# A change to a kernel

A Trainium2 kernel in raw Bass. Each change is traced through the code before it is run; then its result is given, and at the end why.

## The inputs

From the reference program:

~~~python
D_MODEL = 1024
BATCH = 1
SEQ = 256
DEPTH = 2
GRID_W = 64
CTX_LEN = 256
N_EVEN = (DEPTH + 1) // 2
N_ODD = DEPTH // 2
D_FF = 4 * D_MODEL
N_MOD = 6
EPS = 1e-6
F32 = jnp.float32
MLA_HEADS = 8
MLA_NOPE = 64
MLA_ROPE = 32
MLA_V = 64
MLA_QK = MLA_NOPE + MLA_ROPE
MLA_Q_RANK = 3 * D_MODEL // 8
MLA_KV_RANK = D_MODEL // 4
ROPE_THETA = 10000.0
Q_BLOCK = 128
GLA_HEADS = 4
GLA_DK = 64
GLA_DV = 128
GLA_GATE_RANK = 16
GLA_GATE_NORM = 16.0
GLA_CHUNK = 64
GDN_HEADS = 8
GDN_DK = 64
GDN_DV = 128
GDN_CONV = 3
GDN_CHUNK = 64
EVEN_SPLITS = (MLA_Q_RANK, MLA_KV_RANK, MLA_ROPE,
               GLA_HEADS * GLA_DK, GLA_HEADS * GLA_DK, GLA_HEADS * GLA_DV, GLA_HEADS * GLA_DV,
               2 * GLA_GATE_RANK)
EVEN_IN = 2240
MIX_WIDTH = MLA_HEADS * MLA_V + GLA_HEADS * GLA_DV
GDN_QKV = 2 * GDN_HEADS * GDN_DK + GDN_HEADS * GDN_DV
ODD_SPLITS = (GDN_QKV, GDN_HEADS * GDN_DV, 2 * GDN_HEADS, 2 * GDN_HEADS)
ODD_IN = 3104
GDN_WIDTH = GDN_HEADS * GDN_DV
HEAD_DIM = 64
def setup_inputs(seed=0):
    out = dict(first_inputs(seed))
    for name, value in second_inputs(seed + 1).items():
        if name != "x":
            out[name + "_2"] = value
    return out
def setup_inputs(seed=0):
    import zlib
    import numpy as np
    out = dict(_drawn_inputs(seed))
    spreads = {}
    factors = {'mla_q_norm': 8.0,
     'mla_kv_norm': 6.1,
     'gla_gate_bias': 5.291,
     'gla_o_norm': 4.798,
     'gdn_o_norm': 3.016,
     'mem_norm_2': 4.318,
     'b_gate_r_2': 42.192,
     'b_gate_i_2': 8.0,
     'sinks_2': 11.147,
     'norm_kv_2': 8.0}
    for name, (base, spread) in spreads.items():
        noise = np.random.default_rng([zlib.crc32(name.encode()), seed]).standard_normal(out[name].shape)
        drawn = base * np.exp(spread * noise) if base else spread * noise
        out[name] = jnp.asarray(drawn.astype(out[name].dtype))
    for name, factor in factors.items():
        out[name] = (out[name] * factor).astype(out[name].dtype)
    return out
~~~

## The kernel

This version passes the check below. Parts that the changes do not touch are left out, as marked.

~~~python
import numpy as np
import concourse.bass as bass
from concourse import mybir
from contextlib import ExitStack
F32 = mybir.dt.float32
F32R = mybir.dt.float32r
ALU = mybir.AluOpType
ACT = mybir.ActivationFunctionType
AX = mybir.AxisListType
P = 128
D = 1024
KB = D // P
LAT = 256
CTX = 256
T = LAT + CTX
TB = T // P
# ... lines 17 to 20 left out
MH, NOPE, ROPE, MV = 8, 64, 32, 64
# ... lines 22 to 25 left out
GFB = GH * GDK // P
C = 64
NCH = T // C
# ... lines 29 to 35 left out
NH, NDK, NDV = 8, 64, 128
QKB = NH * NDK // P
VB = NH * NDV // P
O_G = 2 * NH * NDK + NH * NDV
O_AB = O_G + NH * NDV
# ... lines 41 to 47 left out
SQH, SKH = 12, 4
# ... lines 49 to 53 left out
AHEAD = 4
TILE = KB * P
UNITS = 12
# ... lines 57 to 60 left out
        self.sem = ctx.enter_context(nc.semaphore(name))
        self.total = 0
    def take(self, n=1):
        base = self.total
# ... lines 65 to 71 left out
    same = (i[:, None] // C) == (i[None, :] // C)
# ... lines 73 to 101 left out
    half = HD // 8
# ... lines 103 to 122 left out
    at, out = 0, {}
# ... lines 124 to 137 left out
def two_block_kernel(nc, d, out):
    ctx = ExitStack()
    with ctx:
# ... lines 141 to 156 left out
        tmp = sb("tmp", [P, 2, T])
# ... lines 158 to 166 left out
        bank = [ctx.enter_context(nc.psum_tensor(f"bank{i}", [P, 512], F32)) for i in range(8)]
# ... lines 168 to 171 left out
        def vector(name):
            at, n = VCOL[name]
            return vec[:, at:at + n]
        ident, ones, ones_half = table("ident"), table("ones"), table("ones_half")
        upto = table("upto").rearrange("p (z i) -> p z i", z=2)
# ... lines 177 to 194 left out
        block_done = sig("block_done")
        evac_act, evac_dve = sig("evac_act"), sig("evac_dve")
# ... lines 197 to 200 left out
        def link(eng, ins):
            chain.total += 1
            ins.then_inc(chain.sem, 1)
            eng.wait_ge(chain.sem, chain.total)
        class Tiles:
            count = 0
            every = []
            def __init__(self, n, source, kb=KB, cols=P):
                self.n, self.source, self.kb, self.cols, self.body = n, source, kb, cols, None
                self.first = Tiles.count
                Tiles.count += n
                Tiles.every.append(self)
            def landing(self, t):
                return ring[:, (self.first + t) % RAW, 0:self.kb * self.cols].rearrange("p (k c) -> p k c", k=self.kb)
            def parts(self, t):
                s, c = (self.first + t) % AHEAD, self.cols
                return tuple((lambda k, x=x: x[:, s, k * c:(k + 1) * c]) for x in (w_hi, w_lo))
            def stationary(self, t):
                s, c = (self.first + t) % AHEAD, self.cols
                return tuple((lambda k, x=x: x[:, s, k * c:k * c + P]) for x in (w_hi, w_lo))
            def two(self, t):
                s = (self.first + t) % AHEAD
                assert s % 2 == 0
                return tuple((lambda k, x=x: x[:, s:s + 2, k * P:(k + 1) * P]) for x in (w_hi, w_lo))
            def wait(self, pe, t, body=None):
                g = self.first + t
                pe.wait_ge(lo_done[g % AHEAD].sem, after(g // AHEAD + 1, body, 1 / AHEAD))
            def done(self, t, block=UNITS - 1):
                return UNITS * (self.first + t) + block + 1
# ... lines 230 to 235 left out
        def split_hi(act, g, body=None):
            if body is None and g >= Tiles.count:
                return
            act.wait_ge(here[g % RAW].sem, after(16 * (g // RAW + 1), body, 16 / RAW))
            if g >= AHEAD:
                act.wait_ge(block_done.sem, after(UNITS * (g - AHEAD + 1), body, UNITS))
            nc.scalar.activation(w_hi[:, g % AHEAD, :], ring[:, g % RAW, :], ACT.Copy).then_inc(hi_done[g % AHEAD].sem, 1)
        def split_lo(dve, g, body=None):
            if body is None and g >= Tiles.count:
                return
            dve.wait_ge(hi_done[g % AHEAD].sem, after(g // AHEAD + 1, body, 1 / AHEAD))
            nc.vector.tensor_tensor(w_lo[:, g % AHEAD, :], ring[:, g % RAW, :], w_hi[:, g % AHEAD, :].bitcast(F32),
                                    ALU.subtract).then_inc(lo_done[g % AHEAD].sem, 1)
# ... lines 249 to 251 left out
        def cols_of(w, c0, n, kb=KB):
            return w[0:kb * P, c0:c0 + n].rearrange("(k p) c -> p k c", p=P)
# ... lines 254 to 260 left out
            def bank(self, n):
                return bank[self.first + n % self.banks]
# ... lines 263 to 269 left out
        def product(pe, dst, lhs, rhs, nk, start=True, stop=True, before=None):
# ... lines 271 to 275 left out
        def split_product(pe, dst, lhs, rhs, nk, start=True, stop=True, before=None):
            for k in range(nk):
                if before is not None:
                    before(k)
                pe.matmul(dst, lhs[0](k), rhs[0](k), start=start and k == 0, stop=False)
                pe.matmul(dst, lhs[0](k), rhs[1](k), start=False, stop=False)
                last = pe.matmul(dst, lhs[1](k), rhs[0](k), start=False, stop=stop and k == nk - 1)
            return last
        def split_products(pe, dsts, lhss, rhs, nk, ready):
            for k in range(nk):
                ready(k)
                last = [split_product(pe, dst, tuple((lambda _, x=x: x(k)) for x in lhs), tuple((lambda _, x=x: x(k)) for x in rhs),
                                      1, start=k == 0, stop=k == nk - 1) for dst, lhs in zip(dsts, lhss)]
            return last
        class Operand:
# ... lines 291 to 295 left out
            def act(self, act, k):
                nc.scalar.activation(self.view(x_hi, k), self.source(k), ACT.Copy).then_inc(xh_done.sem, 1)
# ... lines 298 to 301 left out
            def ready(self, pe, k):
                pe.wait_ge(xl_done.sem, self.base_lo + k + 1)
        def split_x(width, start=0):
            return tuple((lambda k, x=x: x[:, k, start:start + width]) for x in (x_hi, x_lo))
        class Norm:
# ... lines 307 to 310 left out
            def act_squares(self, act, ready=None):
                for k in range(0, self.nk, 2):
                    if ready is not None:
                        ready(act, k)
                    nc.scalar.activation(self.sq(k), self.src(k), ACT.Square).then_inc(sq_act.sem, 1)
            def dve_squares(self, dve, ready=None):
                for k in range(1, self.nk, 2):
                    if ready is not None:
                        ready(dve, k)
                    nc.vector.tensor_tensor(self.sq(k), self.src(k), self.src(k), ALU.mult).then_inc(sq_dve.sem, 1)
            def pe_sums(self, pe):
                for k in range(self.nk):
# ... lines 323 to 326 left out
                    last = pe.matmul(BSUM[:, 0:self.w], ones, self.sq(k), start=k == 0, stop=k == self.nk - 1)
                last.then_inc(sums_done.sem, 1)
            def act_root(self, act):
                act.wait_ge(sums_done.sem, self.sum + 1)
                nc.scalar.activation(rstd[:, 0:self.w], BSUM[:, 0:self.w], ACT.Ln, scale=1.0 / self.n,
                                     bias=eps_col).then_inc(root_done.sem, 1)
                act.wait_ge(root_done.sem, self.root + 1)
                nc.scalar.activation(rstd[:, 0:self.w], rstd[:, 0:self.w], ACT.Exp, scale=-0.5)\
# ... lines 335 to 340 stand in the diff
            def __init__(self, layer, which, width):
                self.l, self.which, self.w = layer, which, width
                self.parts = 2 if width == T else 1
                self.norm = Norm(lambda k: h[:, k, 0:width], lambda k: a[:, k, 0:width], KB, width, D)
                self.scaled, self.hi, self.lo = scaled.take(KB), xh_done.take(KB), xl_done.take(KB)
            def halves(self, k):
                for z in range(self.parts):
                    yield slice(z * LAT, (z + 1) * LAT), z, mod[:, self.l, 3 * self.which * KB + k, z:z + 1]
            def dve(self, dve):
                dve.wait_ge(gains_done.sem, 2 * self.l + self.which + 1)
                self.norm.wait(dve)
# ... lines 352 to 371 left out
            def ready(self, pe, k):
                pe.wait_ge(xl_done.sem, self.lo + k + 1)
# ... lines 374 to 376 left out
        def act_silu_c(act):
# ... lines 378 to 380 left out
            nc.scalar.activation(c_split[:, :], vec[:, 0:KB * 4 + P], ACT.Copy).then_inc(c_parts.sem, 1)
            act.wait_ge(silu_done.sem, 1)
            act.wait_ge(c_parts.sem, 1)
            nc.scalar.activation(c_view[:, :, 0:2], silu_c[:, :, :], ACT.Copy).then_inc(c_parts.sem, 1)
# ... lines 385 to 391 left out
        class Ada:
# ... lines 393 to 396 left out
            def pe_rows(self, pe, t):
                if t == 0:
                    pe.wait_ge(silu_done.sem, 2)
                self.tiles.wait(pe, 2 * t)
                self.tiles.wait(pe, 2 * t + 1)
# ... lines 402 to 408 left out
                ins.then_inc(block_done.sem, 2 * UNITS)
            def pe_turn(self, pe, t):
                pe.wait_ge(evac_act.sem, self.lin.base + t + 1)
# ... lines 412 to 487 left out
        def dve_ada(dve, turned, layer, j0, n):
            dve.wait_ge(ada_turned.sem, turned)
            bias = vector("ada_b").rearrange("p (l j) -> p l j", l=2)[:, layer, j0:j0 + n]
# ... lines 491 to 524 left out
        def pe_even_in(pe):
# ... lines 526 to 531 left out
            for n, (t, c0, m, (dst, i)) in enumerate(even_blocks):
                if n < 2:
                    continue
                t, done, inc, last = even_sync(n)
# ... lines 536 to 548 left out
        def act_even_in(act):
            for n, (t, c0, m, (dst, i)) in enumerate(even_blocks):
                t, done, inc, last = even_sync(n)
# ... lines 552 to 584 left out
        cv.at = 2 * HIDDEN
# ... lines 586 to 630 left out
        def act_mla_project(act):
# ... lines 632 to 634 left out
            for n in range(MH + TB):
                act.wait_ge(mla_mm.sem, MH + n + 1)
                src, dst = (kv_lin.bank(n)[0:NOPE, :], kT[0:NOPE, n, :]) if n < MH else (kv_lin.bank(n)[:, :], vt[:, n - MH, :])
# ... lines 638 to 668 left out
            def wait(self, eng, s, u):
                if u >= 0:
                    eng.wait_ge(s.sem, self.b[s.sem] + u + 1)
# ... lines 672 to 783 left out
            def ready(pe, i):
                hd = i * P // LAT
                if i % (LAT // P) == 0 and hd < MH:
                    pe.wait_ge(rope_done.sem, 2 + hd // 2)
                    pe.wait_ge(copied.sem, hd + 1)
                if i == 0:
                    pe.wait_ge(evac_act.sem, kv_lin.base + MH + TB)
                if i == 1:
                    pe.wait_ge(rope_done.sem, 3)
# ... lines 793 to 812 left out
        cg.at = even_at
        decay = cg(2 * GFB, T)
        qdec, kinv, kend = cg(2 * GFB, T), cg(2 * GFB, T), cg(2 * GFB, T)
        ktok = cg(2 * GFB, TB, P)
# ... lines 817 to 828 left out
        def half(x):
            return slice(x * C, (x + 1) * C)
# ... lines 831 to 933 left out
        def dve_gla(dve):
# ... lines 935 to 948 left out
            for q in range(2 * GFB):
                z = q // GFB
                for hh in range(2):
# ... lines 952 to 954 left out
                    src = bank[6 + hh][:, :].rearrange("p (t i) -> p t i", t=TB)
# ... lines 956 to 961 left out
            for q in range(2 * GFB):
                z, f = q // GFB, q % GFB
                dve.wait_ge(G["updates"], q + 1)
                for n in range(NCH - 1):
                    c = ORDER[z][n]
                    add = bank[c % 2 + 6 * (q % 2)][:, (c // 2) * P:(c // 2 + 1) * P]
# ... lines 968 to 984 left out
        class Projection:
# ... lines 986 to 995 left out
            def done(self, n):
                return n * (UNITS * self.per) + UNITS * (self.tiles.first + self.per)
# ... lines 998 to 1036 left out
        def whole(kb=KB):
# ... lines 1038 to 1053 left out
        class Mlp:
# ... lines 1055 to 1077 left out
            def act(self, act):
                for up, down, res, base in self.parts:
                    def empty(i, n, b):
# ... lines 1081 to 1083 left out
                        nc.scalar.activation(tmp[:, u, 0:self.w], up.lin.bank(u)[:, 0:self.w], ACT.Relu).then_inc(relus.sem, 1)
# ... lines 1085 to 1109 left out
        def squares_ready(total):
            def wait(eng, k):
                if k < 2:
                    eng.wait_ge(evac_dve.sem, total)
            return wait
        def pe_rest0(pe):
            pe.wait_ge(G["roots"], GH)
# ... lines 1117 to 1139 left out
        n3 = Modulated(1, 0, T)
        co = Carve()
        qf, kf = co(QKB, LAT), co(QKB, T)
        vtok, ktk = co(TB, NH * NDV), co(TB, NH * NDK)
        sg = co(VB, LAT)
        ab, la, beta = co(TB, 4 * NH), co(TB, 2 * NH), co(TB, 2 * NH)
        gsum, eg, kef, betaw = co(TB, 2 * NH), co(TB, 2 * NH), co(TB, 2 * NH), co(TB, 2 * NH)
        gend = co(NCH, 2, NH // 2)
        gsm = co(TB, 2 * NH)
        vf = co(2, T)
        co.at -= 2 * T
        BT, BA = co(2, NH, C), co(2, NH, C)
        qdc = co(2, NH // 2, P)
        first_state = co(2, NH // 2, NDV)
        BX, BXT, BY, BC = (co(2, NH, P) for _ in range(4))
        kends = BA
        def state(i, z, hp, rows=slice(0, P)):
            if i % 3 == 0:
                return first_state[rows, z, hp, :]
            if i % 3 == 1:
                return tmp[rows, z, hp * P:(hp + 1) * P]
            return mix[rows, 2 * z + hp // 2, LAT + (hp % 2) * P:LAT + (hp % 2 + 1) * P]
        def WT(z, c):
            return mix[:, 4 + 2 * z + c, LAT:T].rearrange("p (h i) -> p h i", h=NH // 2)
# ... lines 1164 to 1174 stand in the diff
        OS["mixed"] = odd_mixed.sem
        sg_lin = Linear(evac_act, VB)
        def odd_width(n):
            return LAT if n < QKB or n >= NB_CONV else T
        def odd_dst(n):
            if n < QKB:
                return qf[:, n, :]
            return kf[:, n - QKB, :] if n < 2 * QKB else vf[:, n % 2, :]
        def odd_done(n):
            return odd_tiles.done(n)
        def pe_odd_in(pe):
            def turn(n):
                j = n - 2 * QKB
                pe.wait_ge(OS["silu"], n + 1)
                if j >= 2:
                    pe.wait_ge(OS["vals"], j - 1)
# ... lines 1191 to 1202 stand in the diff
                width = odd_width(n)
# ... lines 1204 to 1246 stand in the diff
            return vector("gdn_conv_w").rearrange("p (t n) -> p t n", t=3)[:, tap, n:n + 1]
        def act_odd_in(act):
            def silu(n):
                act.wait_ge(OS["mixed"], n + 1)
                nc.scalar.activation(odd_dst(n), odd_dst(n), ACT.Silu).then_inc(OS["silu"], 1)
            def vals(j):
# ... lines 1253 to 1258 stand in the diff
                if n >= 2 * QKB + 2:
                    vals(n - 2 * QKB - 2)
                act.wait_ge(block_done.sem, odd_done(n))
                if n >= 2 * QKB + 2:
                    act.wait_ge(OS["turned"], n - 2 * QKB - 1)
# ... lines 1264 to 1302 stand in the diff
                x = odd_lin.bank(n)[:, 0:width].rearrange("p (s t) -> p s t", t=LAT)
                y = odd_dst(n).rearrange("p (s t) -> p s t", t=LAT)
                link(dve, nc.vector.scalar_tensor_tensor(out=y[:, :, 1:], in0=x[:, :, 0:LAT - 1], scalar=conv_w(0, n),
                                                         in1=y[:, :, 1:], op0=ALU.mult, op1=ALU.add))
# ... lines 1307 to 1346 stand in the diff
        TBS = ((2, 3), (3, 2), (0, 1), (1, 0))
        LEVELS = 5
        levels = table("levels").rearrange("p (z l c) -> p z l c", z=2, l=LEVELS)
        pairs = table("pairs").rearrange("p (z c) -> p z c", z=2)
        strict = table("strict").rearrange("p (z c) -> p z c", z=2)
        upto64 = table("upto64").rearrange("p (z c) -> p z c", z=2)
        eye64 = table("eye64")
        def heads(m):
            return m.rearrange("p (o c) -> p o c", o=1).broadcast_to((P, NH, C))
        def per_head(m, n=C):
            return m.rearrange("p (h o) -> p h o", o=1).broadcast_to((P, NH, n))
# ... lines 1358 to 1364 left out
        def pe_pair(pe, p):
            lat = p >= 2
            us = [(z, 2 * p + z) for z in range(2)]
            if p == 0:
                pe.wait_ge(gdn_tables.sem, 16)
                pe.wait_ge(OS["cumsd"], 2)
                pe.wait_ge(OS["ktok"], QKB)
# ... lines 1372 to 1474 left out
            if lat:
# ... lines 1476 to 1478 left out
                for b in range(4):
                    par, h2 = b // 2, b % 2
# ... lines 1481 to 1498 left out
        def act_pair(act, p):
            lat = p >= 2
            us = [(z, 2 * p + z) for z in range(2)]
            for z, u in us:
                if lat:
# ... lines 1504 to 1506 left out
                    for par in range(2):
                        for hq in range(2):
                            src = gview(z, hq).rearrange("p (h r) i -> p h r i", r=2)[half(par), :, par, :]
# ... lines 1510 to 1539 left out
        def dve_pair(dve, p):
# ... lines 1541 to 1619 left out
            for st in range(2):
# ... lines 1621 to 1632 left out
                for z, u in us:
# ... lines 1634 to 1642 left out
                    for hp in range(4):
                        add = zb(z, 2)[:, hp * P:(hp + 1) * P]
# ... lines 1645 to 1652 left out
            if lat:
                for b in range(4):
                    par, h2 = b // 2, b % 2
                    dve.wait_ge(N["o"], 4 * (p - 2) + b + 1)
                    for z in range(2):
                        t = slice(TBS[p][z] * P, (TBS[p][z] + 1) * P)
                        dst = mix[:, :, t].rearrange("p (h r) t -> p h r t", r=2)[:, 2 * h2:2 * h2 + 2, par, :]
                        src = obank(b)[:, :].rearrange("p (h z t) -> p h z t", h=2, z=2)[:, :, z, :]
# ... lines 1661 to 1677 left out
        def pool_pair(pool, p):
            lat = p >= 2
            us = [(z, 2 * p + z) for z in range(2)]
            if p == 0:
                pool.wait_ge(gdn_tables.sem, 16)
                pool.wait_ge(evac_act.sem, sg_lin.base + VB)
                pool.wait_ge(OS["cums"], 1)
                pool.wait_ge(OS["cumsd"], 2)
# ... lines 1686 to 1688 left out
            for z, u in us:
                if p >= 1:
                    pool.wait_ge(N["u"], u - 1)
                nc.gpsimd.tensor_tensor(beta_below(z), heads(strict[:, z, :]),
                                        per_head(beta[:, TBS[p][z], z * NH:(z + 1) * NH]), ALU.mult).then_inc(N["eb"], 1)
# ... lines 1694 to 1703 left out
            for z, u in us:
                tb = TBS[p][z]
                pool.wait_ge(OS["ge"], 3)
                pool.wait_ge(N["xb"], u + 1)
                pool.wait_ge(N["at"], u + 1)
                nc.gpsimd.tensor_tensor(kends[:, z], ktk[:, tb, :].rearrange("p (h c) -> p h c", h=NH),
                                        per_head(kef[:, tb, z * NH:(z + 1) * NH]), ALU.mult).then_inc(N["kend"], 1)
        OT = {n: sig("odd_out_" + n).sem for n in ("squares", "sums", "roots", "merged")}
        osq, oroot = a[:, 0:4, :], a[:, 4:8, :]
        def obuf(x, i):
            return x[:, i, :]
        def two_heads(i):
            return mix[:, 2 * i:2 * i + 2, 0:LAT]
        def as_heads(x):
            return x.rearrange("p (h t) -> p h t", h=2)
        def pe_odd_out(pe):
            for i in range(4):
# ... lines 1721 to 1726 stand in the diff
            for i in range(4):
                act.wait_ge(OT["sums"], 4 if i >= 2 else i + 1)
                nc.scalar.activation(obuf(oroot, i), bank[i][:, :], ACT.Ln, scale=1.0 / NDV, bias=eps_col)\
                    .then_inc(OT["roots"], 1)
            for i in range(4):
# ... lines 1732 to 1737 stand in the diff
                                                         in1=as_heads(obuf(oroot, i)), op0=ALU.mult, op1=ALU.mult))
                nc.vector.tensor_tensor(two_heads(i), two_heads(i), sg[:, 2 * i:2 * i + 2, :], ALU.mult)\
                    .then_inc(OT["merged"], 1)
        odd_x = Operand(lambda k: mix[:, k, 0:LAT], KB, slice(0, LAT))
        odd_out = Projection(lambda n, r: dyn(d["gdn_w_out"][0], n * P), whole(), KB, LAT, split_x(LAT), evac_dve)
        odd_res = Residual(odd_out, 1, 0)
        mlp1 = Mlp(1, LAT)
        final = Norm(lambda k: h[:, k, 0:LAT], lambda k: a[:, k, 0:LAT], KB, LAT, D)
        def pe_layer1(pe):
            n3.norm.pe_sums(pe)
# ... lines 1748 to 1773 left out
        def dve_layer1(dve):
# ... lines 1775 to 1787 left out
            final.wait(dve)
# ... lines 1789 to 1800 left out
        ca.at = F2B * LAT
# ... lines 1802 to 1805 left out
        ca.at = HIDDEN
# ... lines 1807 to 1814 left out
        B = {n: sig("b2_" + n) for n in b2_names}
# ... lines 1816 to 1839 left out
            def ready(self, pe, k):
                self.x.ready(pe, k)
# ... lines 1842 to 1868 left out
            def ready(self, eng, k):
                eng.wait_ge(B["post"].sem, self.base + k + 1)
        class Blocks:
# ... lines 1872 to 1898 left out
            def done(self, n):
                m = len(self.blocks)
                return self.tiles.done(n) if n < m else self.tiles.done(m, 0 if n + 1 < self.n else 2 * UNITS - 1)
# ... lines 1902 to 1986 left out
        for hd in range(SQH):
            kv, par = hd // (SQH // SKH), hd % 2
# ... lines 1989 to 2049 left out
        def act_second(act):
# ... lines 2051 to 2054 left out
            for n in range(LB):
                act.wait_ge(block_done.sem, in_a.done(n))
                nc.scalar.activation(xc[:, n, :], in_a.lin.bank(n)[:, 0:LAT], ACT.Identity, scale=cw[:, 3, n:n + 1],
                                     bias=vector("conv_b_2")[:, n:n + 1]).then_inc(B["scaled"].sem, 1)
# ... lines 2059 to 2072 left out
            for j, (dst, name) in enumerate(((gr, "b_gate_r_2"), (gi, "b_gate_i_2"))):
                for n in range(LB):
                    act.wait_ge(B["gate_mm"].sem, LB * j + n + 1)
                    nc.scalar.activation(dst[:, n, :], gate_lin.bank(LB * j + n)[:, 0:LAT], ACT.Sigmoid,
                                         bias=vector(name)[:, n:n + 1]).then_inc(evac_act.sem, 1)
# ... lines 2078 to 2111 left out
        def dve_second(dve):
# ... lines 2113 to 2141 left out
            dve.wait_ge(evac_act.sem, gate_lin.base + 2 * LB)
# ... lines 2143 to 2173 left out
        def sp_end(sp):
            for k in range(0, KB, 4):
                sp.wait_ge(B["post"].sem, ffn_b.post.base + k + 4)
                sp.dma_start(out[:, k:k + 4, :], h[:, k:k + 4, 0:LAT]).then_inc(stored.sem, 16)
            sp.wait_ge(stored.sem, 32)
        stored = sig("stored")
        def sp_tiles(sp, g):
            def load(t, source, loop=None):
# ... lines 2182 to 2185 left out
                if at >= RAW:
                    sp.wait_ge(lo_done[(at - RAW) % AHEAD].sem, after((at - RAW) // AHEAD + 1, loop, 1 / AHEAD))
                sp.dma_start(dst, source).then_inc(here[at % RAW].sem, 16)
            if g.body is None:
                for t in range(g.n):
                    if g is ada_a_tiles and t == RAW:
                        sp.dma_start(h[:, :, :], d["xt"]).then_inc(loaded.sem, 16)
                        sp.dma_start(tab[:, 0:TURN_AT + TURN_SIZES[0]], d["tab"]).then_inc(loaded.sem, 16)
                    load(t, g.source(t))
            else:
                with sp.Fori(0, g.n // g.body) as i:
# ... lines 2197 to 2201 left out
            if k < 2:
                eng.wait_ge(loaded.sem, 16 * SMALL)
        block = ctx.enter_context(nc.Block())
        @block.sync
        def _(sp):
            sp.dma_start(vec[:, :], d["vec"]).then_inc(vec_here.sem, 16)
            for group in Tiles.every:
# ... lines 2209 to 2215 stand in the diff
                    sp.wait_ge(scaled.sem, n3.scaled + KB)
                    sp.dma_start(h[:, :, LAT:T], d["memt"]).then_inc(B["mem"].sem, 16)
                    sp.wait_ge(N["oc"], 8)
                    sp.dma_start(turn(2), d["tab2"]).then_inc(B["mem"].sem, 16)
                    for z, name in enumerate(("w_gate_r_2", "w_gate_i_2")):
                        sp.dma_start(w_gates[z], d[name][0].rearrange("h i j -> i h j")).then_inc(B["gate_w"].sem, 16)
                sp_tiles(sp, group)
            sp_end(sp)
        @block.gpsimd
        def _(pool):
# ... lines 2226 to 2229 left out
        def _(act):
            act_silu_c(act)
            for g in range(AHEAD):
                split_hi(act, g)
# ... lines 2234 to 2247 left out
        def _(dve):
# ... lines 2249 to 2254 left out
            norm_q.dve_squares(dve, lambda e, k: e.wait_ge(evac_act.sem, even_lin.base + 5))
# ... lines 2256 to 2263 left out
        def _(pe):
# ... lines 2265 to 2282 left out
def laid_out(inputs):
# ... lines 2284 to 2305 left out
    up, bias = np.asarray(inputs["gla_gate_up"])[0], np.asarray(inputs["gla_gate_bias"])[0]
    at = TCOL["mla_rope"][0]
# ... lines 2308 to 2323 left out
~~~

## The check

Each version is built for the chip and then run in the instruction-level simulator with its race detector on. The run must end, and the outputs must be finite and agree with the reference within bounds. A version can fail by a data race, a semaphore race, a deadlock, NaN or inf, wrong values, a read of memory that it has not written, or a refusal by the build. The simulator fills memory that was never written with NaN and refuses most reads of bytes that still belong to an earlier tile.

## Change 1, to the kernel above

~~~diff
--- before.py
+++ after.py
@@ -335,6 +335,8 @@
                     .then_inc(rstd_done.sem, 1)
             def wait(self, eng):
                 eng.wait_ge(rstd_done.sem, self.rstd + 1)
+        def root_table():
+            nc.scalar.preload_act_table_set("natural_log_exp_and_others")
         scaled = sig("scaled")
         eps_col = vec[:, NVEC - 1:NVEC]
         class Modulated:
@@ -1164,11 +1166,12 @@
         U = a[:, 0:4, :].rearrange("p k t -> p (k t)").rearrange("p (z h v) -> p z h v", z=2, h=NH)
         QKT = a[:, 4:8, :].rearrange("p k t -> p (k t)").rearrange("p (z h i) -> p z h i", z=2, h=NH)
         odd_names = ("gates_in", "scaled", "silu", "turned", "vals", "sq", "sums", "logs", "roots", "normed", "kturn", "ktok",
-                     "sp", "gates", "cums", "cumsd", "ge")
+                     "sp", "gates", "cums", "cumsd", "ge", "ab_rows", "ab_turned", "gate_silu")
         OS = {n: sig("odd_" + n).sem for n in odd_names}
         w_odd = d["gdn_w_in"][0]
+        AB_KB = KB // 2
+        ab_tiles = Tiles(2, lambda t: cols_of(w_odd[t * AB_KB * P:(t + 1) * AB_KB * P, :], O_AB, 4 * NH, kb=AB_KB), AB_KB, 4 * NH)
         odd_tiles = Tiles(O_AB // P, lambda t: cols_of(w_odd, P * t, P))
-        ab_tiles = Tiles(2, lambda t: cols_of(w_odd, O_AB + 2 * NH * t, 2 * NH), KB, 2 * NH)
         NB_CONV = 2 * QKB + VB
         odd_mixed = sig("odd_mixed")
         odd_lin = Linear(odd_mixed, NB_CONV)
@@ -1191,12 +1194,56 @@
                 for tb in range(TB):
                     ins = pe.transpose(bank[2 + j % 2][:, tb * P:(tb + 1) * P], vf[:, n % 2, tb * P:(tb + 1) * P], ident)
                 ins.then_inc(OS["turned"], 1)
+            def add_up(i):
+                n = NORM_ORDER[i]
+                pe.wait_ge(OS["sq"], i + 1)
+                if i == 2:
+                    pe.wait_ge(OS["vals"], VB)
+                if i >= 4:
+                    pe.wait_ge(OS["logs"], i - 3)
+                pe.matmul(sum_bank(i)[:, 0:odd_width(n)], ones_half, odd_sq(n), start=True, stop=True).then_inc(OS["sums"], 1)
+            def key_turn(f):
+                pe.wait_ge(OS["normed"], f + 1)
+                if f >= 2:
+                    pe.wait_ge(OS["ktok"], f - 1)
+                for tb in range(TB):
+                    ins = pe.transpose(bank[6 + f % 2][:, tb * P:(tb + 1) * P], kf[:, f, tb * P:(tb + 1) * P], ident)
+                ins.then_inc(OS["kturn"], 1)
+            def ab_turn():
+                pe.wait_ge(OS["ab_rows"], 1)
+                for tb in range(TB):
+                    ins = pe.transpose(bank[7][:, tb * 32:(tb + 1) * 32], ab_rows[:, tb * P:(tb + 1) * P], ident[0:32, 0:32])
+                ins.then_inc(OS["ab_turned"], 1)
+            def cumulate():
+                pe.wait_ge(OS["gates"], 1)
+                for tb in range(TB):
+                    for z in range(2):
+                        pe.matmul(bank[7][:, tb * 16 + z * NH:tb * 16 + (z + 1) * NH], upto[:, z, :],
+                                  la[:, tb, z * NH:(z + 1) * NH], start=True, stop=True)
+                    pe.matmul(bank[7][:, 64 + tb * 16:64 + (tb + 1) * 16], ones_half, la[:, tb, :], start=True, stop=True)
+                for c in range(NCH):
+                    at = (c % 2) * 64 + (c // 2) * 16
+                    ins = pe.matmul(bank[6][:, at:at + 16], ones[half(c % 2), :], la[half(c % 2), c // 2, :],
+                                    start=True, stop=True)
+                ins.then_inc(OS["cums"], 1)
+            for n in range(2):
+                ab_tiles.wait(pe, n)
             for n in range(2):
                 odd_tiles.wait(pe, n)
                 odd_lin.free(pe, n)
-            for ins in split_products(pe, [odd_lin.bank(n)[:, 0:odd_width(n)] for n in range(2)],
-                                      [odd_tiles.parts(n) for n in range(2)], split_x(LAT), KB, lambda k: n3.ready(pe, k)):
-                ins.then_inc(block_done.sem, UNITS)
+            for k in range(KB):
+                n3.ready(pe, k)
+                w, x = ab_tiles.stationary(k // AB_KB), split_x(T)
+                ins = split_product(pe, bank[6][:, :], [lambda _, w=w[i]: w(k % AB_KB) for i in range(2)],
+                                    [lambda _, x=x[i]: x(k) for i in range(2)], 1, start=k == 0, stop=k == KB - 1)
+                if k % AB_KB == AB_KB - 1:
+                    ins.then_inc(block_done.sem, UNITS)
+                for n in range(2):
+                    w, x = odd_tiles.parts(n), split_x(odd_width(n))
+                    ins = split_product(pe, odd_lin.bank(n)[:, 0:odd_width(n)], [lambda _, w=w[i]: w(k) for i in range(2)],
+                                        [lambda _, x=x[i]: x(k) for i in range(2)], 1, start=k == 0, stop=k == KB - 1)
+                    if k == KB - 1:
+                        ins.then_inc(block_done.sem, UNITS)
             for n in range(2, NB_CONV + VB):
                 lin, i = (odd_lin, n) if n < NB_CONV else (sg_lin, n - NB_CONV)
                 odd_tiles.wait(pe, n)
@@ -1204,43 +1251,20 @@
                 lin.free(pe, i)
                 split_product(pe, lin.bank(i)[:, 0:width], odd_tiles.parts(n), split_x(width), KB)\
                     .then_inc(block_done.sem, UNITS)
+                if n == 3:
+                    ab_turn()
+                if n == 8:
+                    cumulate()
                 if 2 * QKB < n <= NB_CONV:
                     turn(n - 1)
-            for z in range(2):
-                ab_tiles.wait(pe, z)
-                for tb in range(TB):
-                    ins = split_product(pe, bank[6][:, tb * 32 + z * 16:tb * 32 + (z + 1) * 16], split_x(P, tb * P),
-                                        ab_tiles.parts(z), KB)
-                ins.then_inc(block_done.sem, UNITS)
-            for n in range(2 * QKB):
-                pe.wait_ge(OS["sq"], n + 1)
-                if n == 0:
-                    pe.wait_ge(OS["vals"], VB)
-                if n >= 4:
-                    pe.wait_ge(OS["logs"], n - 3)
-                width = odd_width(n)
-                pe.matmul(bank[(2, 3, 4, 5)[n % 4]][:, 0:width], ones_half, odd_sq(n), start=True, stop=True)\
-                    .then_inc(OS["sums"], 1)
-            pe.wait_ge(OS["gates"], 1)
-            pe.wait_ge(evac_act.sem, sg_lin.base + VB)
-            for tb in range(TB):
-                for z in range(2):
-                    pe.matmul(bank[7][:, tb * 16 + z * NH:tb * 16 + (z + 1) * NH], upto[:, z, :], la[:, tb, z * NH:(z + 1) * NH],
-                              start=True, stop=True)
-                pe.matmul(bank[7][:, 64 + tb * 16:64 + (tb + 1) * 16], ones_half, la[:, tb, :], start=True, stop=True)
-            for c in range(NCH):
-                ins = pe.matmul(bank[c % 2][:, (c // 2) * 16:(c // 2 + 1) * 16], ones[half(c % 2), :], la[half(c % 2), c // 2, :],
-                                start=True, stop=True)
-            ins.then_inc(OS["cums"], 1)
-            for f in range(QKB):
-                pe.wait_ge(OS["normed"], QKB + f + 1)
-                if f == 0:
-                    pe.wait_ge(OS["logs"], 2 * QKB)
-                if f >= 2:
-                    pe.wait_ge(OS["ktok"], f - 1)
-                for tb in range(TB):
-                    ins = pe.transpose(bank[2 + f % 2][:, tb * P:(tb + 1) * P], kf[:, f, tb * P:(tb + 1) * P], ident)
-                ins.then_inc(OS["kturn"], 1)
+                if n >= NB_CONV:
+                    add_up(i)
+                if i >= 4 and n >= NB_CONV:
+                    key_turn(i - 4)
+        NORM_ORDER = list(range(QKB, 2 * QKB)) + list(range(QKB))
+        ab_rows = tmp[0:32, 0, :]
+        def sum_bank(i):
+            return bank[(4, 5, 2, 3)[i % 4]]
         def odd_sq(n):
             return mix[:, n, 0:odd_width(n)]
         def conv_w(tap, n):
@@ -1253,6 +1277,34 @@
                 act.wait_ge(OS["turned"], j + 1)
                 nc.scalar.activation(vtok[:, :, j * P:(j + 1) * P], bank[2 + j % 2][:, :].rearrange("p (t f) -> p t f", t=TB),
                                      ACT.Copy).then_inc(OS["vals"], 1)
+            def gate_logs():
+                act.wait_ge(OS["gates_in"], 1)
+                nc.scalar.activation(gsm[:, :, :], ab[:, :, 0:16], ACT.Abs).then_inc(OS["sp"], 1)
+                act.wait_ge(OS["sp"], 1)
+                nc.scalar.activation(gsm[:, :, :], gsm[:, :, :], ACT.Exp, scale=-1.0).then_inc(OS["sp"], 1)
+                nc.scalar.activation(beta[:, :, :], ab[:, :, 16:32], ACT.Exp, scale=-1.0)
+                nc.scalar.activation(eg[:, 0, :], vector("gdn_a_log"), ACT.Exp)
+                act.wait_ge(OS["sp"], 2)
+                nc.scalar.activation(gsm[:, :, :], gsm[:, :, :], ACT.Ln, bias=1.0).then_inc(OS["sp"], 1)
+            def decays():
+                act.wait_ge(OS["cumsd"], 1)
+                nc.scalar.activation(eg[:, :, :], gsum[:, :, :], ACT.Exp).then_inc(OS["ge"], 1)
+                nc.scalar.activation(kef[:, :, :], kef[:, :, :], ACT.Exp).then_inc(OS["ge"], 1)
+                nc.scalar.activation(gend[:, :, :, :], gend[:, :, :, :], ACT.Exp).then_inc(OS["ge"], 1)
+            def root(i):
+                n = NORM_ORDER[i]
+                act.wait_ge(OS["sums"], i + 1)
+                nc.scalar.activation(odd_sq(n), sum_bank(i)[:, 0:odd_width(n)], ACT.Ln, bias=eps_col).then_inc(OS["logs"], 1)
+                act.wait_ge(OS["logs"], i + 1)
+                nc.scalar.activation(odd_sq(n), odd_sq(n), ACT.Exp, scale=-0.5).then_inc(OS["roots"], 1)
+            def key_copy(f):
+                act.wait_ge(OS["kturn"], f + 1)
+                nc.scalar.activation(ktk[:, :, f * P:(f + 1) * P], bank[6 + f % 2][:, :].rearrange("p (t f) -> p t f", t=TB),
+                                     ACT.Copy).then_inc(OS["ktok"], 1)
+            act.wait_ge(block_done.sem, ab_tiles.done(1))
+            nc.scalar.activation(ab_rows, bank[6][0:32, :], ACT.Copy).then_inc(OS["ab_rows"], 1)
+            for t in range(2):
+                split_hi(act, ab_tiles.first + t + AHEAD)
             for n in range(NB_CONV):
                 if n >= 1:
                     silu(n - 1)
@@ -1264,39 +1316,63 @@
                 nc.scalar.activation(odd_dst(n), odd_lin.bank(n)[:, 0:odd_width(n)], ACT.Copy, scale=conv_w(1, n))\
                     .then_inc(OS["scaled"], 1)
                 split_hi(act, odd_tiles.first + n + AHEAD)
+                if n == 5:
+                    root_table()
+                    gate_logs()
             silu(NB_CONV - 1)
+            root_table()
             for i in range(VB):
                 act.wait_ge(block_done.sem, odd_done(NB_CONV + i))
-                nc.scalar.activation(sg[:, i, :], sg_lin.bank(i)[:, 0:LAT], ACT.Silu).then_inc(evac_act.sem, 1)
+                nc.scalar.activation(sg[:, i, :], sg_lin.bank(i)[:, 0:LAT], ACT.Copy).then_inc(evac_act.sem, 1)
                 split_hi(act, odd_tiles.first + NB_CONV + i + AHEAD)
                 if i < 2:
                     vals(VB - 2 + i)
-            for z in range(2):
-                split_hi(act, ab_tiles.first + z + AHEAD)
-            act.wait_ge(OS["gates_in"], 1)
-            nc.scalar.activation(gsm[:, :, :], ab[:, :, 0:16], ACT.Abs).then_inc(OS["sp"], 1)
-            act.wait_ge(OS["sp"], 1)
-            nc.scalar.activation(gsm[:, :, :], gsm[:, :, :], ACT.Exp, scale=-1.0).then_inc(OS["sp"], 1)
-            nc.scalar.activation(beta[:, :, :], ab[:, :, 16:32], ACT.Exp, scale=-1.0)
-            nc.scalar.activation(eg[:, 0, :], vector("gdn_a_log"), ACT.Exp)
-            act.wait_ge(OS["sp"], 2)
-            nc.scalar.activation(gsm[:, :, :], gsm[:, :, :], ACT.Ln, bias=1.0).then_inc(OS["sp"], 1)
-            for n in range(2 * QKB):
-                act.wait_ge(OS["sums"], n + 1)
-                nc.scalar.activation(odd_sq(n), bank[(2, 3, 4, 5)[n % 4]][:, 0:odd_width(n)], ACT.Ln, bias=eps_col)\
-                    .then_inc(OS["logs"], 1)
-            for n in range(2 * QKB):
-                act.wait_ge(OS["logs"], n + 1)
-                nc.scalar.activation(odd_sq(n), odd_sq(n), ACT.Exp, scale=-0.5).then_inc(OS["roots"], 1)
-            act.wait_ge(OS["cumsd"], 1)
-            nc.scalar.activation(eg[:, :, :], gsum[:, :, :], ACT.Exp).then_inc(OS["ge"], 1)
-            nc.scalar.activation(kef[:, :, :], kef[:, :, :], ACT.Exp).then_inc(OS["ge"], 1)
-            nc.scalar.activation(gend[:, :, :, :], gend[:, :, :, :], ACT.Exp).then_inc(OS["ge"], 1)
-            for f in range(QKB):
-                act.wait_ge(OS["kturn"], f + 1)
-                nc.scalar.activation(ktk[:, :, f * P:(f + 1) * P], bank[2 + f % 2][:, :].rearrange("p (t f) -> p t f", t=TB),
-                                     ACT.Copy).then_inc(OS["ktok"], 1)
+                if i == 0:
+                    decays()
+                else:
+                    root(i - 1)
+                if i >= 5:
+                    key_copy(i - 5)
+            root(VB - 1)
+            key_copy(QKB - 1)
         def dve_odd_in(dve):
+            def square(i):
+                n = NORM_ORDER[i]
+                dve.wait_ge(OS["silu"], n + 1)
+                nc.vector.tensor_tensor(odd_sq(n), odd_dst(n), odd_dst(n), ALU.mult).then_inc(OS["sq"], 1)
+            def normed(i):
+                n = NORM_ORDER[i]
+                dve.wait_ge(OS["roots"], i + 1)
+                nc.vector.scalar_tensor_tensor(out=odd_dst(n), in0=odd_dst(n), scalar=NDK ** -0.5 if n < QKB else 1.0,
+                                               in1=odd_sq(n), op0=ALU.mult, op1=ALU.mult).then_inc(OS["normed"], 1)
+            def gates_in():
+                dve.wait_ge(OS["ab_turned"], 1)
+                link(dve, nc.vector.tensor_copy(ab[:, :, :], bank[7][:, 0:128].rearrange("p (t c) -> p t c", t=TB)))
+                bias = vector("gdn_dt_bias").rearrange("p (o c) -> p o c", o=1).broadcast_to((P, TB, 16))
+                nc.vector.tensor_tensor(ab[:, :, 0:16], ab[:, :, 0:16], bias, ALU.add).then_inc(OS["gates_in"], 1)
+                dve.wait_ge(OS["gates_in"], 1)
+                nc.vector.tensor_scalar(la[:, :, :], ab[:, :, 0:16], 0.0, None, ALU.max)
+            def gates():
+                dve.wait_ge(OS["sp"], 3)
+                link(dve, nc.vector.tensor_tensor(la[:, :, :], la[:, :, :], gsm[:, :, :], ALU.add))
+                link(dve, nc.vector.tensor_tensor(la[:, :, :], la[:, :, :], eg[:, 0:1, :].broadcast_to((P, TB, 16)), ALU.mult))
+                nc.vector.tensor_scalar(la[:, :, :], la[:, :, :], -1.0, None, ALU.mult).then_inc(OS["gates"], 1)
+                link(dve, nc.vector.tensor_scalar(beta[:, :, :], beta[:, :, :], 1.0, None, ALU.add))
+                nc.vector.reciprocal(beta[:, :, :], beta[:, :, :])
+            def sums():
+                dve.wait_ge(OS["cums"], 1)
+                link(dve, nc.vector.tensor_copy(gsum[:, :, :].rearrange("p t c -> p (t c)"), bank[7][:, 0:64]))
+                nc.vector.tensor_tensor(kef[:, :, :].rearrange("p t c -> p (t c)"), bank[7][:, 64:128],
+                                        gsum[:, :, :].rearrange("p t c -> p (t c)"), ALU.subtract)
+                for cp in range(2):
+                    for par in range(2):
+                        src = bank[6][half(par), cp * 64:cp * 64 + 64].rearrange("p (c x) -> p c x", c=TB)
+                        src = src.rearrange("p c (z h r) -> p c z h r", z=2, r=2)[:, :, :, :, par]
+                        dst = gend[half(par), :, :, :].rearrange("p (c r) z h -> p c r z h", r=2)[:, :, cp]
+                        ins = nc.vector.tensor_copy(dst, src)
+                ins.then_inc(OS["cumsd"], 1)
+            for t in range(2):
+                split_lo(dve, ab_tiles.first + t + AHEAD)
             for n in range(NB_CONV):
                 dve.wait_ge(OS["scaled"], n + 1)
                 width = odd_width(n)
@@ -1307,40 +1383,22 @@
                 nc.vector.scalar_tensor_tensor(out=y[:, :, 0:LAT - 1], in0=x[:, :, 1:], scalar=conv_w(2, n),
                                                in1=y[:, :, 0:LAT - 1], op0=ALU.mult, op1=ALU.add).then_inc(OS["mixed"], 1)
                 split_lo(dve, odd_tiles.first + n + AHEAD)
-            for i in range(VB + 2):
-                split_lo(dve, odd_tiles.first + NB_CONV + i + AHEAD)
-            for n in range(2 * QKB):
-                dve.wait_ge(OS["silu"], n + 1)
-                nc.vector.tensor_tensor(odd_sq(n), odd_dst(n), odd_dst(n), ALU.mult).then_inc(OS["sq"], 1)
-            dve.wait_ge(block_done.sem, ab_tiles.done(1))
-            link(dve, nc.vector.tensor_copy(ab[:, :, :], bank[6][:, 0:128].rearrange("p (t c) -> p t c", t=TB)))
-            bias = vector("gdn_dt_bias").rearrange("p (o c) -> p o c", o=1).broadcast_to((P, TB, 16))
-            nc.vector.tensor_tensor(ab[:, :, 0:16], ab[:, :, 0:16], bias, ALU.add).then_inc(OS["gates_in"], 1)
-            dve.wait_ge(OS["gates_in"], 1)
-            link(dve, nc.vector.tensor_scalar(la[:, :, :], ab[:, :, 0:16], 0.0, None, ALU.max))
-            dve.wait_ge(OS["sp"], 3)
-            link(dve, nc.vector.tensor_tensor(la[:, :, :], la[:, :, :], gsm[:, :, :], ALU.add))
-            link(dve, nc.vector.tensor_tensor(la[:, :, :], la[:, :, :], eg[:, 0:1, :].broadcast_to((P, TB, 16)), ALU.mult))
-            nc.vector.tensor_scalar(la[:, :, :], la[:, :, :], -1.0, None, ALU.mult).then_inc(OS["gates"], 1)
-            link(dve, nc.vector.tensor_scalar(beta[:, :, :], beta[:, :, :], 1.0, None, ALU.add))
-            link(dve, nc.vector.reciprocal(beta[:, :, :], beta[:, :, :]))
-            for n in range(2 * QKB):
-                dve.wait_ge(OS["roots"], n + 1)
-                nc.vector.scalar_tensor_tensor(out=odd_dst(n), in0=odd_dst(n), scalar=NDK ** -0.5 if n < QKB else 1.0,
-                                               in1=odd_sq(n), op0=ALU.mult, op1=ALU.mult).then_inc(OS["normed"], 1)
-            dve.wait_ge(OS["cums"], 1)
-            link(dve, nc.vector.tensor_copy(gsum[:, :, :].rearrange("p t c -> p (t c)"), bank[7][:, 0:64]))
-            nc.vector.tensor_tensor(kef[:, :, :].rearrange("p t c -> p (t c)"), bank[7][:, 64:128],
-                                    gsum[:, :, :].rearrange("p t c -> p (t c)"), ALU.subtract)
-            for cp in range(2):
-                for par in range(2):
-                    src = bank[cp][half(par), 0:64].rearrange("p (c x) -> p c x", c=TB)
-                    src = src.rearrange("p c (z h r) -> p c z h r", z=2, r=2)[:, :, :, :, par]
-                    dst = gend[half(par), :, :, :].rearrange("p (c r) z h -> p c r z h", r=2)[:, :, cp]
-                    ins = nc.vector.tensor_copy(dst, src)
-            ins.then_inc(OS["cumsd"], 1)
+                if n == 4:
+                    gates_in()
+                if n == 6:
+                    gates()
+                if n == 10:
+                    sums()
+                if n >= 2 * QKB:
+                    square(n - 2 * QKB)
             dve.wait_ge(OS["ge"], 1)
             nc.vector.tensor_tensor(betaw[:, :, :], beta[:, :, :], eg[:, :, :], ALU.mult).then_inc(OS["cumsd"], 1)
+            for i in range(VB):
+                split_lo(dve, odd_tiles.first + NB_CONV + i + AHEAD)
+                if i >= 2:
+                    normed(i - 2)
+            normed(VB - 2)
+            normed(VB - 1)
         pair_names = ("g", "d", "qe", "clamp", "e", "em", "kk", "aa", "xb", "at", "atc", "xtb", "qk", "qkt", "ct", "y", "yc", "zx",
                       "zt", "xs", "xts", "tts", "u", "uc", "wt", "wtc", "kend", "ws", "vn", "su", "ss", "o", "oc", "qdec", "clear", "eb")
         N = {n: sig("gdn_" + n).sem for n in pair_names}
@@ -1721,6 +1779,8 @@
                 pe.wait_ge(OT["squares"], i + 1)
                 pe.matmul(bank[i][:, :], ones, obuf(osq, i), start=True, stop=True).then_inc(OT["sums"], 1)
         def act_odd_out(act):
+            nc.scalar.activation(sg[:, :, :], sg[:, :, :], ACT.Silu).then_inc(OS["gate_silu"], 1)
+            root_table()
             act.wait_ge(N["oc"], 8)
             for i in range(4):
                 nc.scalar.activation(as_heads(obuf(osq, i)), two_heads(i), ACT.Square).then_inc(OT["squares"], 1)
@@ -1732,6 +1792,7 @@
                 act.wait_ge(OT["roots"], i + 1)
                 nc.scalar.activation(obuf(oroot, i), obuf(oroot, i), ACT.Exp, scale=-0.5).then_inc(OT["roots"], 1)
         def dve_odd_out(dve):
+            dve.wait_ge(OS["gate_silu"], 1)
             for i in range(4):
                 dve.wait_ge(OT["roots"], 4 + i + 1)
                 link(dve, nc.vector.scalar_tensor_tensor(out=two_heads(i), in0=two_heads(i), scalar=vector("gdn_o_norm"),
@@ -2209,7 +2270,7 @@
                 if group is even_tiles:
                     sp.dma_start(w_uq, cols_of(d["mla_w_uq"][0], 0, MH * MQK, kb=QB)).then_inc(mla_here.sem, 16)
                     sp.dma_start(w_ukv, cols_of(d["mla_w_ukv"][0], 0, MH * (NOPE + MV), kb=KVB)).then_inc(mla_here.sem, 16)
-                if group is odd_tiles:
+                if group is ab_tiles:
                     sp.wait_ge(G["merged"], GH)
                     sp.dma_start(turn(1), d["tab1"]).then_inc(gdn_tables.sem, 16)
                 if group is mlp1.parts[0][0].tiles:
~~~

### Trace

1. The hunks, in order.
   - `root_table` is a new helper that preloads an ACT table set.
   - `ab_tiles` becomes two tiles of 4 row blocks × 32 columns, placed before `odd_tiles`. Three semaphores are added.
   - PE: the ab product goes to bank 6 inside the first k loop. `ab_turn` uses bank 7, `cumulate` banks 7 and 6, `add_up` banks 4,5,2,3, and `key_turn` banks 6,7.
   - ACT: the ab evacuation goes to `tmp[0:32, 0, :]`. Gate logs, decays, roots and key copies are interleaved, and `sg` is stored raw.
   - DVE: squares, gates, sums and normalisation are interleaved.
   - `act_odd_out` applies Silu to `sg`, and `dve_odd_out` waits for it. The tab1 DMA hook moves to `ab_tiles`.

2. Does the ab tile read the right weights? O_AB = 2048+1024 = 3072, and 3072+32 = 3104 = ODD_IN. Tile t covers rows 512t to 512t+511. `k // AB_KB` and `k % AB_KB` give tile 0 blocks 0..3 for k=0..3 and tile 1 for k=4..7. `stationary` takes columns k*32 to k*32+128, at most 224 of 1024. The extra columns feed output rows 32..127, and only `bank[6][0:32, :]` is read. `split_hi` copies the full ring slot, so those columns of `w_hi` are written. Closed.

3. Do the tile counts still agree? The group pair still holds 26 tiles, so later `first` values are unchanged. The first four are ab0, ab1, odd0, odd1, exactly AHEAD=4 slots. `block_done` gets 12 at k=3 (ab0), 12 at k=7 (ab1), then 12 each for odd0 and odd1: the order `done` assumes. ACT splits ab.first+4 and +5 (odd2, odd3), then odd.first+n+4. DVE matches, with VB trips in place of VB+2. The last split is odd.first+27, the same global tile as before. Closed.

4. Is `tmp` or bank 6 still busy? ACT copies after `block_done >= ab_tiles.done(1)`, and the PE's last ab matmul follows `n3.ready(pe, 7)`. The modulation code is partly left out, but its final `xl_done` precedes this copy. The norm's PSUM read precedes `n3.ready` through `rstd_done`. `ab_turn` waits `ab_rows` 1, and its operands are [32,128] and `ident[0:32,0:32]` with a [128,32] output. Closed.

5. Could the conv trips deadlock?
   - PE runs `ab_turn` after n=3. DVE n=4 waits for it, then signals `gates_in`.
   - ACT n=5 waits `gates_in` and raises `sp` to 3. DVE n=6 takes `sp` 3 and raises `gates`.
   - PE after n=8 takes `gates` and raises `cums`. DVE n=10 takes `cums` and raises `cumsd` 1.
   - No producer waits on its consumer. The unlinked `la` max and the reciprocal of `beta` are followed by linked conv instructions before their next readers.
   Closed.

6. The gate trips, i = n-16. PE i=0: `turn(15)`, `add_up(0)`. ACT i=0: `vals(6)`, `decays`. ACT i=1: `vals(7)`, `root(0)`. PE i=2 waits `vals` 8, already reachable. DVE i=2 runs `normed(0)` on roots 1. PE i=4 waits `logs` 1 and `normed` 1, both available. ACT i=5 runs `key_copy(0)`; PE i=6 needs `ktok` 1. At i=7, `ktok` 2 comes from ACT i=6, whose wait is on `block_done` of n=22. The tail does `root(7)`, `key_copy(3)`, `normed(6)`, `normed(7)`: eight roots, four copies, eight norms. No cycle.

7. Which orders did the removed waits carry? The old PE wait `logs` 2*QKB protected the sum banks. `pe_pair` waits `ktok` QKB, and `key_copy(3)` follows `root(7)` on ACT, so it now covers both sum banks and `sg` banks. `cumsd` 2 no longer implies normalised `qf`. `qf` is latent-only, so its natural use is p >= 2, behind earlier pair work of DVE issued after `normed(7)`; the reading lines are left out. Pool's wait on all eight `sg` evacuations follows `vals(7)`, so `vf`, which `BT` overlays, is free. No fault is shown.

8. Are banks 6 and 7 reused safely between engines? `cumulate` overwrites bank 7 after `gates`, behind DVE's copy of ab, and bank 6 after `ab_rows`. `key_turn` waits `normed`, issued by DVE after `sums()`. Engine against engine is ordered.

9. What do PE writes do inside bank 6? The loop is `at = (c % 2) * 64 + (c // 2) * 16` with `ones[half(c % 2), :]` as stationary and `bank[6][:, at:at + 16]` as output. c=0 contracts partitions 0..63 into columns 0..15. c=1 contracts 64..127 into columns 64..79. c=2 returns to 0..63 at columns 16..31. c=7 uses 64..127 at columns 112..127. All outputs cover the same 128 partitions.
   The two halves are different row tiles. The Trainium skill's PSUM page says different row tiles cannot access one bank at the same time. It measures a collision at four or more fp32 columns per matmul, and leaves synchronisation to software. The TensorE page says matmuls on different row groups overlap, starting a few ns apart. In-order completion therefore does not separate the writes.

10. Does anything separate them? Only the last matmul carries `.then_inc(OS["cums"], 1)`, and no wait stands between trips. The removed line used `bank[c % 2]`, one bank per half, so neighbouring row tiles never shared a bank. GLA likewise reads updates from `bank[c % 2 + 6 * (q % 2)]`. The disjoint columns do not help, since the conflict goes by bank and quadrant. This suspicion stays open.

11. Values of that sum: DVE reads `bank[6][half(par), cp*64:cp*64+64]`, matching `at`, so the arithmetic is correct if the writes land. `start=True, stop=True` on each means no accumulation to lose.

12. Output side: the Silu on `sg` is in place on ACT, `gate_silu` reaches 1, and DVE waits for 1 before multiplying. Whether the builder takes `preload_act_table_set` is not shown; Copy, Abs and Square are cheap functions, and exp and ln share the named set.

13. Weighing: tile counts, slot order, semaphore values and cross-engine reuse all close. What remains is eight back-to-back matmuls alternating between two row tiles in bank 6 with nothing ordering them, where the old code used two banks. That is a PSUM bank conflict by the chip's rule. It is met in `cumulate` on every schedule that overlaps row tiles. The remaining doubt is whether the check reports two writes of one engine. The forecast is a bank conflict, with a pass close behind.

Verdict before the run: it fails with a data race (chance of passing: 46 in 100).

### Result

The version failed with a data race.

~~~text
PsumBankConflict: PSUM bank conflict (core 0): PE WRITE(bank6) and the earlier PE WRITE(bank6) both use PSUM bank 6, partitions 0-31, and nothing orders them: the earlier instruction is PE instruction #3943 and engine PE is only synchronized with PE instructions through #3882. PSUM collision: two Tensor Engine matmuls from different row tiles (stationary operands at SBUF partitions 0 and 64, tiling mode 64x128) write the same PSUM bank quadrant (partitions 0-127 and 0-127) without ordering. The PE array runs different row tiles of one tiling mode concurrently; on trn2 this is NRT error 1004 (PSUM_COLLISION) at 4 or more fp32 columns per matmul and silently wrong sums at 1-2 columns.
Prior Instruction I-12610 :  PE Matmult out=[dt.float32@bank6_set:[[512, 128], [1, 16]]] in=[dt.float32@arena_set+11392:[[24576, 64], [1, 16]], dt.float32@tables_set+128:[[1730, 64], [1, 128]]] start_tensor_calc=True stop_tensor_calc=True tile_size=(64, 128) tile_position=(0, 0) 
Current Instruction I-12611 :  PE Matmult out=[dt.float32@bank6_set+64:[[512, 128], [1, 16]]] in=[dt.float32@arena_set+1584256:[[24576, 64], [1, 16]], dt.float32@tables_set+110848:[[1730, 64], [1, 128]]] start_tensor_calc=True stop_tensor_calc=True tile_size=(64, 128) tile_position=(64, 0) 
~~~

## Trying a fix

Steps 9 and 10 found it: in `cumulate`, I-12610 (stationary at partition 0) and I-12611 (partition 64, columns from 64) both write bank 6 unordered. Each half needs its own bank; bank 4 likely stays idle until `add_up(0)`, and `sums` must follow.

~~~diff
--- before.py
+++ after.py
@@ -1223,6 +1223,6 @@
                     pe.matmul(bank[7][:, 64 + tb * 16:64 + (tb + 1) * 16], ones_half, la[:, tb, :], start=True, stop=True)
                 for c in range(NCH):
-                    at = (c % 2) * 64 + (c // 2) * 16
-                    ins = pe.matmul(bank[6][:, at:at + 16], ones[half(c % 2), :], la[half(c % 2), c // 2, :],
+                    at = (c // 2) * 16
+                    ins = pe.matmul(bank[(6, 4)[c % 2]][:, at:at + 16], ones[half(c % 2), :], la[half(c % 2), c // 2, :],
                                     start=True, stop=True)
                 ins.then_inc(OS["cums"], 1)
@@ -1367,5 +1367,5 @@
                 for cp in range(2):
                     for par in range(2):
-                        src = bank[6][half(par), cp * 64:cp * 64 + 64].rearrange("p (c x) -> p c x", c=TB)
+                        src = bank[(6, 4)[cp]][half(par), 0:64].rearrange("p (c x) -> p c x", c=TB)
                         src = src.rearrange("p c (z h r) -> p c z h r", z=2, r=2)[:, :, :, :, par]
                         dst = gend[half(par), :, :, :].rearrange("p (c r) z h -> p c r z h", r=2)[:, :, cp]
~~~

Even chunks stay in bank 6 and odd chunks go to bank 4, so no two row tiles share a bank, and `sums` reads the same values. `add_up(0)` next writes bank 4 after `turn(15)` waits `silu` 16, which follows `mixed` 16 and so the DVE's `sums`. The new risk is a left-out user of bank 4, since the Linear banks are not printed. A later fault in `pe_pair`, hidden by the stop, weighs about as much; a pass is likelier. Chance of passing: 77 in 100.

The patched version passed the check.

The run confirms that the two-bank split and the matching reads in `sums` pass; it was not run on a chip. The patch cures the fault, adds no wait and gives up no part of the change. "Each half needs its own bank" is too strong: a wait between neighbouring trips would also order them, at the cost of their overlap. That bank 4 is idle before `add_up(0)` was a guess at left-out lines. No other printed place needs mending.

## Why change 1 failed

The deciding rule is in the Trainium skill's PSUM page: different row tiles must not access one bank and quadrant at the same time, and software has to keep them apart. Before the change, `bank[c % 2]` gave each row tile its own bank. A chip would be harmed: the page measured error 1004 at four or more fp32 columns per matmul, and each matmul here writes 16. This kernel was not run on a chip.

The trace in hindsight. The forecast was right. Step 9 decided it by following the row tiles trip by trip, and step 10 by finding no wait and the earlier separate banks. The result settles step 13's doubt: the checker does report two unordered writes of one engine. Step 4 on the modulation code, step 7 on the pair readers and step 12 on `preload_act_table_set` rested partly on left-out lines or unseen builder behaviour. The patched version keeps those accesses and passed the check, which settles nothing about a chip.

To carry over. When a change moves matmuls whose operands lie in different row tiles into a single PSUM bank, check each pair that shares a quadrant of it for something that orders the two. Disjoint columns and PE issue order do not separate different row tiles of one tiling mode in one bank and quadrant.
